# A change to a kernel

A Trainium2 kernel in raw Bass. Each change is traced through the code before it is run; then its result is given, and at the end why.

## The inputs

From the reference program:

~~~python
D_MODEL = 1024
BATCH = 1
SEQ = 512
DEPTH = 1
DEC_BATCH = 1
DEC_SEQ = 32
PAST_LEN = 256
CHUNK = 64
Q_BLOCK = 128
HG_HEADS = 4
HG_KDIM = 128
HG_VDIM = 128
HG_WIDTH = HG_HEADS * HG_KDIM
FOX_HEADS = 8
FOX_HEAD_DIM = 64
FOX_WIDTH = FOX_HEADS * FOX_HEAD_DIM
MIX_WIDTH = HG_WIDTH + FOX_WIDTH
IN_SPLITS = [HG_WIDTH, 2 * HG_WIDTH, 3 * HG_WIDTH, 4 * HG_WIDTH,
             4 * HG_WIDTH + FOX_WIDTH, 4 * HG_WIDTH + 2 * FOX_WIDTH, 4 * HG_WIDTH + 3 * FOX_WIDTH]
IN_COLS = 4 * HG_WIDTH + 3 * FOX_WIDTH + FOX_HEADS
N_EXPERTS = 16
N_GROUPS = 4
EXPERTS_PER_GROUP = N_EXPERTS // N_GROUPS
TOP_K = 2
D_EXPERT = 512
N_MOD = 6
FOX_F_BIAS_INIT = 3.0
EPS = 1e-6
kernel_name = 'hybrid_hgrn2_fox_moe_stream_step'
_drawn_inputs = setup_inputs
def setup_inputs(seed: int = 0) -> dict:
    key = jax.random.key(seed)
    ks = jax.random.split(key, 24)
    f32 = jnp.float32
    def nrm(k, shape, scale=1.0):
        return jax.random.normal(k, shape, f32) * scale
    d_in = D_MODEL ** -0.5
    return {
        'x_prompt': nrm(ks[0], (BATCH, SEQ, D_MODEL)),
        'x_sample': nrm(ks[1], (DEC_BATCH, DEC_SEQ, D_MODEL)),
        'cache_fox_k': nrm(ks[2], (DEPTH, DEC_BATCH, PAST_LEN, FOX_HEADS, FOX_HEAD_DIM)),
        'cache_fox_v': nrm(ks[3], (DEPTH, DEC_BATCH, PAST_LEN, FOX_HEADS, FOX_HEAD_DIM)),
        'cache_fox_logf': jax.nn.log_sigmoid(FOX_F_BIAS_INIT + nrm(ks[4], (DEPTH, DEC_BATCH, PAST_LEN, FOX_HEADS))),
        'state_hgrn': nrm(ks[5], (DEPTH, DEC_BATCH, HG_HEADS, HG_KDIM, HG_VDIM), 0.5),
        'c_prompt': nrm(ks[6], (BATCH, D_MODEL)),
        'c_sample': nrm(ks[7], (DEC_BATCH, D_MODEL)),
        'norm_mix_gain': 1.0 + nrm(ks[8], (DEPTH, D_MODEL), 0.02),
        'norm_ffn_gain': 1.0 + nrm(ks[9], (DEPTH, D_MODEL), 0.02),
        'w_ada': nrm(ks[10], (DEPTH, D_MODEL, N_MOD * D_MODEL), 0.5 * d_in),
        'b_ada': nrm(ks[11], (DEPTH, N_MOD * D_MODEL), 0.02),
        'w_in': nrm(ks[12], (DEPTH, D_MODEL, IN_COLS), d_in),
        'hg_lower_bounds': nrm(ks[13], (DEPTH, HG_WIDTH), 0.1),
        'hg_norm_gain': 1.0 + nrm(ks[14], (DEPTH, HG_WIDTH), 0.02),
        'fox_f_bias': FOX_F_BIAS_INIT + nrm(ks[15], (DEPTH, FOX_HEADS), 0.1),
        'fox_out_gain': 1.0 + nrm(ks[16], (DEPTH, FOX_WIDTH), 0.02),
        'w_out': nrm(ks[17], (DEPTH, MIX_WIDTH, D_MODEL), MIX_WIDTH ** -0.5),
        'w_router': nrm(ks[18], (D_MODEL, N_EXPERTS), d_in),
        'b_router': nrm(ks[19], (N_EXPERTS,), 0.01),
        'w_exp_gate': nrm(ks[20], (DEPTH, N_EXPERTS, D_MODEL, D_EXPERT), d_in),
        'w_exp_up': nrm(ks[21], (DEPTH, N_EXPERTS, D_MODEL, D_EXPERT), d_in),
        'w_exp_down': nrm(ks[22], (DEPTH, N_EXPERTS, D_EXPERT, D_MODEL), D_EXPERT ** -0.5),
        'final_norm_gain': 1.0 + nrm(ks[23], (D_MODEL,), 0.02),
    }
def setup_inputs(seed=0):
    import zlib
    import numpy as np
    out = dict(_drawn_inputs(seed))
    spreads = {}
    factors = {'state_hgrn': 8.0,
     'hg_norm_gain': 28.959,
     'fox_out_gain': 16.862,
     'final_norm_gain': 8.467,
     'norm_ffn_gain': 4.035}
    for name, (base, spread) in spreads.items():
        noise = np.random.default_rng([zlib.crc32(name.encode()), seed]).standard_normal(out[name].shape)
        drawn = base * np.exp(spread * noise) if base else spread * noise
        out[name] = jnp.asarray(drawn.astype(out[name].dtype))
    for name, factor in factors.items():
        out[name] = (out[name] * factor).astype(out[name].dtype)
    return out
~~~

## The kernel

This version passes the check below. Parts that the changes do not touch are left out, as marked.

~~~python
from contextlib import ExitStack
import concourse.bass as bass
from concourse import mybir
F32 = mybir.dt.float32
I32 = mybir.dt.int32
ALU = mybir.AluOpType
ACT = mybir.ActivationFunctionType
AX = mybir.AxisListType
P = 128
D = 1024
KT = D // P
SEQ, NDEC, PAST = 512, 32, 256
TOK = SEQ + NDEC
HALF = TOK // 2
NTILE = 5
ROWS = [P] * 4 + [NDEC]
HGH, HW = 4, 512
FH, FD = 8, 64
NE, NG, EPG = 16, 4, 4
DE = 512
FT = DE // P
ET = 32
CAPT = (TOK + ET - 1) // ET
MAXT = 2 * NE + 2 * TOK // ET
QD = D // 4
EPS = 1e-6
SLOT = 2048
# ... lines 28 to 31 left out
def levels(n):
    return [i for i, half in enumerate(LEVELS) if 2 * half <= n]
def bcast(ap, parts):
    return ap.partition_broadcast(parts)
def build(nc, a, out):
    ctx = ExitStack()
    with ctx:
        def sb(name, shape, dt=F32):
            return ctx.enter_context(nc.sbuf_tensor(name, shape, dt))
# ... lines 41 to 48 stand in the diff
        st = sb("stats", [P, 160])
        bank = [ctx.enter_context(nc.psum_tensor(f"bank{i}", [P, 512], F32)) for i in range(8)]
        def view(t, off, *shape):
            n = 1
            for s in shape:
                n *= s
            v = t[:, off:off + n]
            if len(shape) == 2:
                v = v.rearrange("p (a b) -> p a b", b=shape[1])
# ... lines 58 to 64 stand in the diff
        bb = view(R, 4352, HGH, TOK)
        v_hg = view(R, 6528, NTILE, HW)
        G = view(R, 9088, NTILE, HW)
        v_fox = view(R, 11648, NTILE, HW)
# ... lines 69 to 75 stand in the diff
        kE = [view(t, 4608, HGH, P) for t in (W, xflat)]
        attT = [view(W, 5120 + 512 * n, HGH, P) for n in range(2)]
        squares = view(W, WA + 5632, HGH, P)
        S_sample = view(W, 6144, HGH, P)
        kET = view(W, WA + 5120, HGH, P)
        att6 = view(W, WA + 6144, 2, 6, 32)
        attd = view(W, WA + 6528, HGH, 32)
        S = view(W, WA + 6656, HGH, P)
# ... lines 84 to 107 left out
        kcT = view(hflat, 2 * D, 4, PAST)
# ... lines 109 to 112 left out
        oT = view(W, WA + 6144, 4, P)
        wff = view(W, WA + 7872, KT, FH)
        mod1 = view(R, 0, 2, 2 * D)
# ... lines 116 to 127 stand in the diff
            return nc.dram_tensor(name, shape, dt, kind="Internal").ap()
        mod_d = dram("mod_d", (2, 6 * D))
# ... lines 130 to 135 stand in the diff
            where[name] = len(plan)
            plan.append((name, b, eng))
        grp("cT", 0, "act")
        for i in range(NTILE):
            grp(f"hT{i}0", 2 + 2 * (i % 2), "act")
            grp(f"hT{i}1", 3 + 2 * (i % 2), "act")
# ... lines 142 to 164 left out
        for step, after in reversed(list(zip(range(-1, NTILE), (1, 4, 6, 8, 10, 11)))):
# ... lines 166 to 218 left out
        for i in range(4):
            for c in range(2):
# ... lines 221 to 225 left out
                    if i == 3:
                        grp("r30", 0, "act")
                grp(f"y{i}{c}", 4 + (2 * i + c + 1) % 4, "dve")
        grp("r31", 1, "act")
        grp("lg3", 3, "dve")
        grp("pos", 3, "dve")
        grp("tab", 6, "dve")
        grp("gates", 6, "dve")
        pe_done = sem("pe_done")
        read_out = {"act": sem("act_read_out"), "dve": sem("dve_read_out")}
        rank, before, last = {}, {}, {}
        count = {"act": 0, "dve": 0}
        for name, b, eng in plan:
            count[eng] += 1
            rank[name] = (eng, count[eng])
            before[name] = last.get(b)
            last[b] = name
        def filled(eng, name):
            eng.wait_ge(pe_done, where[name] + 1)
        def taken(eng, name):
            who, n = rank[name]
            eng.wait_ge(read_out[who], n)
        order = {"act": [], "dve": []}
        def read(eng, name, ins):
            assert rank[name] == (eng, len(order[eng]) + 1), name
            order[eng].append(name)
            ins.then_inc(read_out[eng], 1)
# ... lines 253 to 260 left out
        s_w = [sem(f"slot{i}_in") for i in range(8)]
# ... lines 262 to 293 left out
        s_fo = sem("fox_out_ready")
        s_mod1 = sem("mod12_in")
# ... lines 296 to 301 stand in the diff
        s_brt = sem("router_weights_in")
        s_rc = sem("routing_constants_ready")
# ... lines 304 to 307 left out
        s_rd = sem("routing_ready")
        s_dv = sem("dve_step")
# ... lines 310 to 312 left out
        def vlink(dve, ins):
            steps["dve"] += 1
            ins.then_inc(s_dv, 1)
            dve.wait_ge(s_dv, steps["dve"])
# ... lines 317 to 353 left out
        def loaded(eng, name):
            s, value, _, _ = loads[name]
            eng.wait_ge(s_w[s], value)
# ... lines 357 to 363 stand in the diff
        s_idx = sem("index_copied")
# ... lines 365 to 371 left out
        s_yd = sem("down_done")
# ... lines 373 to 382 left out
        T0 = 4 * D
# ... lines 384 to 388 left out
        before4 = view(R, T0 + 160, EPG, EPG)
        gts = view(R, T0 + 240, NTILE, NE)
        t80 = [view(R, T0 + 320 + 80 * n, NTILE, NE) for n in range(6)]
        g20 = [view(R, T0 + 800 + 20 * n, NTILE, NG) for n in range(8)]
        brt = view(R, T0 + 960, NE)
        s5 = [view(R, T0 + 992 + 8 * n, NTILE) for n in range(6)]
        gA, gB = view(R, T0 + 912, NTILE), view(R, T0 + 920, NTILE)
        tri = view(R, T0 + 1072, P)
# ... lines 397 to 406 stand in the diff
        dst = view(R, T0 + 1444, 2 * NTILE)
        dst_i = view(R, T0 + 1454, 2 * NTILE).bitcast(I32)
        tile_i = view(R, T0 + 1072 - 32, 2 * NTILE).bitcast(I32)
        dst_r = view(R, T0 + 976, 2 * NTILE)
        dst_t = view(R, T0 + 1056, 2 * NTILE)
# ... lines 412 to 430 stand in the diff
        s_rg = sem("row_gates_ready")
        s_part = sem("outputs_added")
        s_comb = sem("residual_added")
        s_fsq = sem("final_square")
        s_fin = sem("final_ready")
        s_out = [sem(f"y_out{i}") for i in range(2)]
# ... lines 437 to 448 stand in the diff
                sp.wait_ge(*two_before)
            dst = wexp(par)[piece // 2]
            src = (wg, wu, wd)[piece // 2][:, bass.ds(e, 1), :, :].rearrange("p o k f -> p (o k) f")
            ks = dst.shape[1] // 2
            ks = slice((piece % 2) * ks, (piece % 2 + 1) * ks)
            sp.dma_start(dst[:, ks, :], src[:, ks, :]).then_inc(s_we[par][place % 2], 16)
        def load_x(sp):
            for i in range(4):
                sp.dma_start(x[:, i, :], a["x_prompt"][0, i * P:(i + 1) * P, :]).then_inc(s_x[i], 16)
            sp.dma_start(x[0:NDEC, 4, :], a["x_sample"][0]).then_inc(s_x[4], 16)
        @block.sync
        def _(sp):
# ... lines 461 to 465 left out
            for name, _, _ in ring:
# ... lines 467 to 474 left out
                if name.startswith("ada"):
                    r, k = int(name[3]), int(name[5])
                    sp.dma_start(wslot(name, SLOT)[:, 0, :], w_ada[:, k, r * SLOT:(r + 1) * SLOT]).then_inc(s_w[s], 16)
                elif name.startswith("wo"):
                    k = int(name[2])
                    sp.dma_start(wslot(name, D), w_out[:, 2 * k:2 * k + 2, :]).then_inc(s_w[s], 16)
# ... lines 481 to 483 left out
            def first_pieces(e, places, pieces):
                for place, piece in zip(places, pieces):
                    load_piece(sp, e, place, e, piece, recent.pop(0))
                    recent.append((s_we[e][place % 2], 16 * (place // 2 + 1)))
# ... lines 488 to 513 stand in the diff
                        sp.sem_inc(s_released, 1)
                    if piece == 4:
                        sp.wait_ge(s_yd, done + 1)
                        sp.sem_inc(s_released, 1)
                    if piece < 2:
                        before = (s_we[par - 1][piece], uses * 48 + 48 if par else uses * 48)
# ... lines 520 to 529 stand in the diff
                sp.sem_inc(s_released, 1)
            def load_y(i):
                n = ROWS[i]
                sp.dma_start(ya[i][0:n, :], y_d[i * P:i * P + n, :]).then_inc(s_ya[i], 16)
                sp.dma_start(yb[i][0:n, :], y_d[TOK + i * P:TOK + i * P + n, :]).then_inc(s_ya[i], 16)
            for i in FIN:
                load_y(i)
            for m, i in enumerate(FIN):
                n = ROWS[i]
                sp.wait_ge(s_fin, m + 1)
                sp.dma_start(out["y_prompt"][0, i * P:i * P + n, :] if i < 4 else out["y_sample"][0],
                             ya[i][0:n, :]).then_inc(s_out[m % 2], 16)
# ... lines 542 to 547 left out
        def _(pool):
# ... lines 549 to 554 left out
            g.memset(cpad[:], 0.0).then_inc(s_cpad, 1)
            g.iota(ip, [[0, 32]], base=0, channel_multiplier=1)
            g.iota(it, [[1, 32]], base=0, channel_multiplier=0).then_inc(s_iota, 1)
            bada = a["b_ada"].rearrange("l (r j n) -> r (l j) n", r=3, j=4)
            plink(pool, g.memset(badd, 0.0))
            def bias_rows(r):
                for gi in range(2):
                    pool.dma_start(badd[gi:gi + 97:32, :], bada[r]).then_inc(s_badd, 16)
            def mod_rows(r):
                taken(pool, f"ada{r}")
                for gi in range(2):
                    pool.dma_start(mod_d[gi, r * SLOT:(r + 1) * SLOT].rearrange("(j n) -> j n", j=4),
                                   msb[gi:gi + 97:32, :]).then_inc(s_modw, 16)
# ... lines 568 to 570 left out
            pool.dma_start(hgain, bcast(a["hg_norm_gain"][0], P)).then_inc(s_small, 16)
# ... lines 572 to 576 left out
            for h in range(HGH):
                taken(pool, f"hq{h}1")
                g.tensor_scalar(qs[:, h, :], qs[:, h, :], float(P) ** -0.5, None, ALU.mult).then_inc(s_qs, 1)
# ... lines 580 to 609 left out
            pool.dma_start(out["fox_logf_sample"][0, 0], lfo[0:NDEC, 4, :]).then_inc(s_lout, 16)
            pool.dma_start(ck_d, cf[0:8, 0:SEQ]).then_inc(s_ckw, 16)
            pool.dma_start(cks_d, cf[0:8, SEQ:SEQ + PAST + NDEC]).then_inc(s_ckw, 16)
# ... lines 613 to 617 left out
            pool.dma_start(ckB.rearrange("p h t -> p (h t)"), bcast(ck_d.rearrange("h t -> (h t)"), P)).then_inc(s_ckr, 16)
# ... lines 619 to 627 left out
            pool.dma_start(ckS[0:NDEC].rearrange("p h t -> p (h t)"),
                           bcast(cks_d.rearrange("h t -> (h t)"), NDEC)).then_inc(s_ckr, 16)
            pool.dma_start(fgain, bcast(a["fox_out_gain"][0], P)).then_inc(s_ckr, 16)
# ... lines 631 to 648 left out
            for gi in range(2):
                n = P if gi == 0 else NDEC
                pool.dma_start(mod1[0:n, gi, :], bcast(mod_d[gi, SLOT:2 * SLOT], n)).then_inc(s_mod1, 16)
                pool.dma_start(mod2[0:n, gi, :], bcast(mod_d[gi, 4 * D:5 * D], n)).then_inc(s_mod1, 16)
            pool.dma_start(ngain, bcast(a["norm_ffn_gain"][0], P)).then_inc(s_mod1, 16)
            for gi in range(2):
                pool.dma_start(mrow[16 * gi:16 * gi + 16, :], mod_d[gi, 3 * D:5 * D].rearrange("(r q) -> r q", q=P)).then_inc(s_mrow, 16)
# ... lines 656 to 661 left out
            pool.dma_start(brt, bcast(a["b_router"], P)).then_inc(s_brt, 16)
# ... lines 663 to 668 left out
            g.iota(iota_r, [[0, P // ET], [1, ET]], base=0, channel_multiplier=0, allow_small_or_imprecise_dtypes=True)
            g.iota(quarter_i, [[0, 1]], base=0, channel_multiplier=1)
            g.iota(iota_t, [[1, MAXT + 2]], base=0, channel_multiplier=0, allow_small_or_imprecise_dtypes=True)
            for c in range(2):
                g.iota(entry[:, c * NTILE:(c + 1) * NTILE, 0], [[P, NTILE]], base=-8 * TOK, channel_multiplier=1,
                       allow_small_or_imprecise_dtypes=True)
                ins = g.iota(entry[:, c * NTILE:(c + 1) * NTILE, 1], [[P, NTILE]], base=(c - 8) * TOK, channel_multiplier=1,
                             allow_small_or_imprecise_dtypes=True)
# ... lines 677 to 684 stand in the diff
            last_quarter, last_y = pool.to_reg(4 * TOK - 1), pool.to_reg(8 * TOK - 1)
            h2_quarters = h2_d.rearrange("t (g d) -> (t g) d", g=4)
            y_quarters = y_d.rearrange("t (g d) -> (t g) d", g=4)
            def gather(par):
                pool.sem_inc(s_begun, 1)
                pool.indirect_dma_start(xg[:, par * QD:(par + 1) * QD], None, h2_quarters,
                                        bass.IndirectOffsetOnAxis(ap=gather_rows[par], axis=0),
                                        bounds_check=last_quarter, oob_is_err=False).then_inc(s_gath[par], 16)
            def scatter(par):
                pool.sem_inc(s_begun, 1)
# ... lines 695 to 697 left out
            for n in range(2):
                g.tensor_copy(gather_rows[n], tseq[:, n, 0:1]).then_inc(s_idx, 1)
                pool.wait_ge(s_idx, n + 1)
                gather(n)
            def next_gather(u, par):
                pool.wait_ge(s_xs, u * 2 + (par + 1))
                g.tensor_copy(gather_rows[par], tseq[:, bass.ds(u * 2 + (par + 2), 1), 0]).then_inc(s_idx, 1)
            def next_scatter(u, par):
                if not isinstance(u, int):
                    pool.wait_ge(s_yst[par], u * 16)
                g.tensor_copy(scatter_rows[par], tseq[:, bass.ds(u * 2 + par, 1), 1]).then_inc(s_idx, 1)
# ... lines 709 to 732 left out
            for n in range(2):
                pool.wait_ge(s_gath[n], later_pairs * 16 + 32)
                pool.wait_ge(s_yst[n], later_pairs * 16 + 16)
        @block.scalar
        def _(act):
            A = nc.scalar
# ... lines 739 to 744 left out
            for i in range(NTILE):
# ... lines 746 to 749 left out
                A.activation(h1[0][0:n, :], x[0:n, i, :], ACT.Square, accum_out=st[0:n, i:i + 1]).then_inc(s_ss, 1)
# ... lines 751 to 777 left out
            for h in range(HGH):
# ... lines 779 to 781 left out
                A.activation(ex, ex, ACT.Ln, bias=1.0).then_inc(s_ln, 1)
                act.wait_ge(s_kx, h + 1)
                A.activation(kk[:, h, :], fr, ACT.Exp).then_inc(s_kk, 1)
# ... lines 785 to 798 left out
            def exp_levels(i):
                n = ROWS[i]
                for lv in levels(n):
                    seen["lv"] += 1
                    act.wait_ge(s_lv, seen["lv"])
                    A.activation(X[i % 2][:, lv, :, 0:n], X[i % 2][:, lv, :, 0:n], ACT.Exp).then_inc(s_le, 1)
            def exp_ends(i):
                n = ROWS[i]
                act.wait_ge(s_ke, i + 1)
                A.activation(E[i % 2][:, :, 0:n], bb[:, :, i * P:i * P + n], ACT.Exp).then_inc(s_le, 1)
                A.activation(kE[i % 2][:, :, 0:n], kE[i % 2][:, :, 0:n], ACT.Exp).then_inc(s_le, 1)
# ... lines 810 to 812 left out
            A.activation(ssel[0:8, 0:TOK], ssel[0:8, 0:TOK], ACT.Ln, bias=1.0).then_inc(s_ln, 1)
# ... lines 814 to 816 left out
            for item in schedule:
# ... lines 818 to 822 left out
                if item[0] == "hgrn":
                    i = item[1]
                    if i >= 0:
# ... lines 826 to 833 left out
                        for h in range(HGH):
                            A.activation(squares[0:n, h, :], bank[4][0:n, h * P:(h + 1) * P],
                                         ACT.Square, accum_out=st[0:n, 10 + 4 * i + h:11 + 4 * i + h]).then_inc(s_sq, 1)
                    if i + 2 < NTILE:
                        exp_ends(i + 2)
            def fox_squares(n_q):
# ... lines 840 to 844 left out
                A.activation(osq[0:n, :], foxo[0:n, q, :], ACT.Square, accum_out=st[0:n, 80 + n_q:81 + n_q]).then_inc(s_fq, 1)
            for kind, n_q, q, c in fox:
# ... lines 847 to 850 left out
                if kind == "s":
# ... lines 852 to 855 left out
                    for h in (2 * c, 2 * c + 1):
                        taken(act, f"s{q}{h}")
                        sums = 60 + 8 * (n_q % 2) + h
                        A.activation(pp[buf + h % 2][0:n, 0:L], pp[buf + h % 2][0:n, 0:L], ACT.Exp, bias=st[0:n, 50 + h:51 + h], scale=-1.0,
                                     accum_out=st[0:n, sums:sums + 1]).then_inc(s_pexp, 1)
# ... lines 861 to 872 left out
            for i in range(NTILE):
# ... lines 874 to 877 left out
                read("act", f"m{i}0", A.copy(hT[:, 0:4, i * P:i * P + n],
                                             bank[(0, 2)[i % 2]][:, :].rearrange("p (k t) -> p k t", k=4)[:, :, 0:n]))
            filled(act, "mfT")
            read("act", "mfT", A.copy(mfT, bank[4][:, 0:5 * KT].rearrange("p (r k) -> p r k", k=KT)))
            def square_x2(m):
# ... lines 883 to 889 stand in the diff
                if m == 0 and c == 0:
                    act.wait_ge(s_sout, 32)
                filled(act, f"r{i}{c}")
                read("act", f"r{i}{c}", A.copy(x2T[m % 2][:, 4 * c:4 * c + 4, 0:n],
# ... lines 894 to 902 left out
            A.activation(prb, prb, ACT.Exp).then_inc(s_lex, 1)
            act.wait_ge(s_rd, 1)
            total = act.value_load(base_i[0:1, NE:NE + 1], min_val=2 * NE, max_val=MAXT)
            with act.Fori(0, total) as t:
                act.wait_ge(s_gu, t + 1)
                A.activation(hs, bank[2][:, 0:P], ACT.Silu).then_inc(s_sil, 1)
            for m, i in enumerate(FIN):
                n = ROWS[i]
                if m:
                    act.wait_ge(s_fsq, m)
                if i in psums:
                    act.wait_ge(s_part, i)
                    alink(act, A.activation(jk[0:n, 0:512], bank[psums[i][0]][0:n, :], ACT.Square, accum_out=st[0:n, 100 + m:101 + m]))
# ... lines 916 to 922 stand in the diff
            dve.wait_ge(s_lex, 1)
# ... lines 924 to 947 left out
            vlink(dve, V.memset(msk[32:64, 4, :], 0.0))
            V.memset(msk[64:128, 4, :], 0.0).then_inc(s_mk, 1)
            last_h2()
            dve.wait_ge(s_mk, 1)
            filled(dve, "pos")
            vlink(dve, V.tensor_scalar(cnt_i, bank[3][:, NTILE * NE:(NTILE + 1) * NE], float(ET - 1), None, ALU.add))
            vlink(dve, V.tensor_scalar(cnt_i, cnt_i, -ET, None, ALU.bitwise_and))
            vlink(dve, V.tensor_scalar(tf[1], cnt_i, 1.0 / ET, 2.0, ALU.mult, ALU.max))
            vlink(dve, V.tensor_tensor_scan(tf[2], tf[1], tf[1], 0.0, ALU.add, ALU.bypass))
            vlink(dve, V.tensor_tensor(tf[3], tf[2], tf[1], ALU.subtract))
            vlink(dve, V.tensor_scalar(tf[3], tf[3], float(ET), 1.0, ALU.mult, ALU.add))
            pb = bank[3][:, 0:NTILE * NE].rearrange("p (n e) -> p n e", e=NE)
            read("dve", "pos", V.tensor_tensor(t80[2], pb, tf[3].unsqueeze(1).broadcast_to([P, NTILE, NE]), ALU.add))
            taken(dve, "pos")
            vlink(dve, V.tensor_tensor(t80[2], t80[2], msk, ALU.mult))
            V.tensor_reduce(s5[4], t80[2], AX.X, ALU.max)
# ... lines 964 to 977 left out
            V.tensor_tensor(tile_entry, tile_hot.unsqueeze(3).broadcast_to([P, 2 * NTILE, MAXT + 2, 2]),
                            entry.unsqueeze(2).broadcast_to([P, 2 * NTILE, MAXT + 2, 2]), ALU.mult).then_inc(s_oh, 1)
# ... lines 980 to 1000 left out
            dve.sem_inc(s_rd, 1)
# ... lines 1002 to 1006 left out
        def _(dve):
# ... lines 1008 to 1034 left out
            for i in range(NTILE):
# ... lines 1036 to 1038 left out
                V.tensor_scalar(h1[i % 2][0:n, :], x[0:n, i, :], st[0:n, 5 + i:6 + i], None, ALU.mult).then_inc(s_h1, 1)
# ... lines 1040 to 1126 left out
            V.scalar_tensor_tensor(lf[0:8, SEQ + PAST:], cf[0:8, SEQ:TOK], 0.0, ssel[0:8, SEQ:TOK], ALU.min, ALU.subtract).then_inc(s_lf, 1)
# ... lines 1128 to 1130 left out
            V.tensor_scalar(cf[0:8, :], cf[0:8, :], -float(FD) ** 0.5, None, ALU.mult).then_inc(s_cf, 1)
# ... lines 1132 to 1245 left out
            for i in range(NTILE):
                n, c = ROWS[i], 85 + QT.index(i)
                V.scalar_tensor_tensor(foxo[0:n, i, :], foxo[0:n, i, :], st[0:n, c:c + 1], fgain[0:n, :], ALU.mult, ALU.mult).then_inc(s_fo, 1)
# ... lines 1249 to 1259 left out
            for gi in range(2):
                sc = mfT[:, 2 * gi + 1, :]
# ... lines 1262 to 1264 left out
            for gi in range(2):
                ins = V.tensor_tensor(wrt2[:, gi], wrt, mfT[:, 2 * gi + 1, :].unsqueeze(2).broadcast_to([P, KT, NE]), ALU.mult)
            ins.then_inc(s_wrt2, 1)
            vlink(dve, V.memset(prb, 0.0))
# ... lines 1269 to 1280 stand in the diff
                rstd(st[0:ROWS[i], 95 + i:96 + i], st[0:ROWS[i], 90 + i:91 + i], D)
# ... lines 1282 to 1290 stand in the diff
                filled(dve, f"lg{i}")
                read("dve", f"lg{i}", V.scalar_tensor_tensor(prb[0:n, i, :], bank[3 - m % 2][0:n, 0:NE], st[0:n, 95 + i:96 + i],
# ... lines 1293 to 1307 stand in the diff
            dve.wait_ge(s_x2, 2)
            for m in range(1, NTILE):
# ... lines 1310 to 1317 left out
            dve.wait_ge(s_rd, 1)
            dve.sem_inc(s_he, 1)
            total = dve.value_load(base_i[0:1, NE:NE + 1], min_val=2 * NE, max_val=MAXT)
            def reorder_rows(t, place):
                dve.wait_ge(s_gath[0], t // 2 * 16 + 16)
                if not isinstance(t, int) or t:
                    dve.wait_ge(s_gath[1], (t + 1) // 2 * 16)
                V.tensor_copy(xsort, xg[:, bass.ds(place * QD, QD)].rearrange("p (r b) -> p b r", b=KT)).then_inc(s_xs, 1)
# ... lines 1326 to 1332 left out
            dve.sem_inc(s_ye, 1)
            dve.sem_inc(s_fac, 3)
            later_pairs = dve.value_load(base_i[0:1, NE + 2:NE + 3], min_val=NE - 1, max_val=MAXT // 2 - 1)
            def hidden(t):
                dve.wait_ge(s_gu, t + 1)
                turn_rows(t + 1)
                dve.wait_ge(s_sil, t + 1)
                V.tensor_tensor(he.rearrange("p b r -> p r b"), hs.rearrange("p (r b) -> p r b", b=FT),
                                bank[2][:, P:2 * P].rearrange("p (r b) -> p r b", b=FT), ALU.mult).then_inc(s_he, 1)
                reorder_rows(t + 2, t % 2)
            def turn_hidden(t):
                dve.wait_ge(s_he, t + 2)
                dve.wait_ge(s_yd, t + 1)
                V.transpose(heT.rearrange("p b r -> p (b r)"), he.rearrange("p b r -> p (b r)")).then_inc(s_ht, 1)
                dve.wait_ge(s_ht, t + 1)
            def gate_factors(t):
                V.tensor_copy(st[:, 140:142], row_gate[:, :, bass.ds(t, 1)].rearrange("p g o -> p (g o)")).then_inc(s_fac, 1)
                dve.wait_ge(s_fac, t * 3 + 1)
                V.tensor_scalar(factor, gateF[:, 1, :], st[:, 141:142], None, ALU.mult).then_inc(s_fac, 1)
                dve.wait_ge(s_fac, t * 3 + 2)
                V.scalar_tensor_tensor(factor, gateF[:, 0, :], st[:, 140:141], factor, ALU.mult, ALU.add).then_inc(s_fac, 1)
# ... lines 1354 to 1365 stand in the diff
                turn_hidden(t)
# ... lines 1367 to 1369 left out
            with dve.Fori(5, total) as t:
                hidden(t)
# ... lines 1372 to 1376 left out
            gate_factors(total)
            for n in range(2):
                dve.wait_ge(s_yst[n], later_pairs * 16)
            dve.wait_ge(s_yd, total + 1)
            y_out(total - 1, (total + 1) % 2)
            dve.wait_ge(s_ye, total + 1)
            dve.sem_inc(s_ye, 1)
# ... lines 1384 to 1391 stand in the diff
                                           st[:, 130 + first:130 + stop], ALU.add))
                rstd(st[:, 105 + first:105 + stop], st[:, 100 + first:100 + stop], D)
            def normalise(m):
                i = FIN[m]
                n = ROWS[i]
                if i in psums:
                    for c in range(2):
                        cs = slice(c * 512, c * 512 + 512)
# ... lines 1400 to 1410 stand in the diff
            roots(2, 4)
# ... lines 1412 to 1415 left out
        def fox_values(pe, T, n_q, q, c):
# ... lines 1417 to 1431 left out
        def _(pe):
            T = nc.tensor
# ... lines 1434 to 1660 left out
            def turn_x2(m, c):
                i = FFN[m]
                pe.wait_ge(s_x2, 2 * m + c + 1)
# ... lines 1664 to 1706 left out
                    turn_x2(4, 0)
                project(i, 1, range(4, KT))
# ... lines 1709 to 1714 stand in the diff
            flat = msk6.rearrange("p n e -> p (n e)")
            ends = (NTILE + 1) * NE
            T.matmul(bank[3][:, 0:ends], tri, flat, start=True, stop=False)
# ... lines 1718 to 1728 stand in the diff
                ins = T.matmul(bank[6][:, 0:2 * (MAXT + 2)], row_hot[:, j, :], tile_entry[:, j, :, :].rearrange("p t c -> p (t c)"),
                               start=(j == 0), stop=(j == 2 * NTILE - 1))
            end("tab", ins)
            begin("gates")
            pe.wait_ge(s_tg, 1)
            for gi, blocks in enumerate(((0, 1, 2, 3, 5, 6, 7, 8), (4, 9))):
                for j in blocks:
                    ins = T.matmul(bank[6][:, gi * (MAXT + 2):(gi + 1) * (MAXT + 2)], row_hot[:, j, :], tile_hot[:, j, :],
                                   start=(j == blocks[0]), stop=(j == blocks[-1]))
            end("gates", ins)
            pe.wait_ge(s_rd, 1)
            taken(pe, "tab")
            pe.sem_inc(s_yd, 1)
# ... lines 1742 to 1750 left out
            def down(par, n):
                Wd = wexp(par)[2]
                pe.wait_ge(s_ht, n)
                pe.wait_ge(s_ye, n)
                for f in range(FT):
                    for j in range(4):
                        ins = T.matmul(bank[6][32 * j:32 * j + 32, 0:QD], heT[:, f, :], Wd[:, f, j * QD:(j + 1) * QD],
                                       start=(f == 0), stop=(f == FT - 1))
                ins.then_inc(s_yd, 1)
            def expert(par, e, loads_done, first=False, in_order=True):
                for c in range(2):
                    pe.wait_ge(s_we[par][c], loads_done - 16 * in_order)
                nt = pe.value_load(ntile_i[0:1, bass.ds(e, 1)], min_val=2, max_val=CAPT)
# ... lines 1764 to 1770 stand in the diff
                        pe.sem_inc(s_whole, 1)
# ... lines 1772 to 1785 stand in the diff
                    for src in (ya, yb):
                        ins = T.matmul(bank[b][:, :], ident[:, :], src[i][:, c * 512:(c + 1) * 512], start=False, stop=(src is yb))
                ins.then_inc(s_part, 1)
_INS = ['x_prompt', 'x_sample', 'cache_fox_k', 'cache_fox_v', 'cache_fox_logf', 'state_hgrn', 'c_prompt', 'c_sample',
        'norm_mix_gain', 'norm_ffn_gain', 'w_ada', 'b_ada', 'w_in', 'hg_lower_bounds', 'hg_norm_gain', 'fox_f_bias',
        'fox_out_gain', 'w_out', 'w_router', 'b_router', 'w_exp_gate', 'w_exp_up', 'w_exp_down', 'final_norm_gain']
# ... lines 1792 to 1813 left out
~~~

## The check

Each version is built for the chip and then run in the instruction-level simulator with its race detector on. The run must end, and the outputs must be finite and agree with the reference within bounds. A version can fail by a data race, a semaphore race, a deadlock, NaN or inf, wrong values, a read of memory that it has not written, or a refusal by the build. The simulator fills memory that was never written with NaN and refuses most reads of bytes that still belong to an earlier tile.

## Change 1, to the kernel above

~~~diff
--- before.py
+++ after.py
@@ -41,8 +41,7 @@
         def sem(name):
             return ctx.enter_context(nc.semaphore(name))
         W = sb("weights", [P, 12 * SLOT])
-        x = sb("x", [P, NTILE, D])
-        hT = sb("hT", [P, KT, TOK])
+        XH = sb("x_hT", [P, NTILE * D + KT * TOK])
         R = sb("R", [P, 18560])
         ident = sb("ident", [P, P])
         cpad = sb("cpad", [P, KT, 32])
@@ -58,7 +57,8 @@
             if len(shape) == 3:
                 v = v.rearrange("p (a b c) -> p a b c", b=shape[1], c=shape[2])
             return v
-        hflat = hT[:, :, :].rearrange("p k t -> p (k t)")
+        x, hT = view(XH, 0, NTILE, D), view(XH, NTILE * D, KT, TOK)
+        xflat, hflat = XH[:, 0:NTILE * D], XH[:, NTILE * D:]
         WA = 8 * SLOT
         qs = view(R, 0, HGH, TOK)
         kk = view(R, 2176, HGH, TOK)
@@ -69,7 +69,6 @@
         fqT = view(R, 14208, 4, TOK)
         fkT = view(R, 16384, 4, TOK)
         foxo = v_hg
-        xflat = x[:, :, :].rearrange("p n d -> p (n d)")
         X = [view(t, 0, 7, HGH, P) for t in (W, xflat)]
         E = [view(t, 3584, HGH, P) for t in (W, xflat)]
         qE = [view(t, 4096, HGH, P) for t in (W, xflat)]
@@ -116,12 +115,12 @@
         mod2 = view(W, WA + 4096, 2, D)
         ngain = view(W, WA + 7168, D)
         wrt = view(R, 5776, KT, NE)
-        gt = [view(W, WA + 3072, 512), view(W, WA + 3584, 512)]
+        gt = view(R, 4416, 512)
         mrow = view(R, 6000, P)
         mfT = view(R, 6128, 5, KT)
-        wrt2 = view(R, 6168, 2, KT, NE)
-        shift_lg = view(R, 6424, 2, NE)
-        h2 = [view(R, 6528 + n * D, D) for n in range(NTILE)]
+        wrt2 = view(cpad[:, :, :].rearrange("p k c -> p (k c)"), 0, 2, KT, NE)
+        shift_lg = view(R, 6168, 2, NE)
+        h2 = [view(R, 6272 + n * D, D) for n in range(2)]
         x2T = [view(W, WA + 6144, KT, P), view(W, WA + 7168, KT, P)]
         FFN = [4, 0, 1, 2, 3]
         def dram(name, shape, dt=F32):
@@ -130,6 +129,7 @@
         ck_d = dram("ck_d", (FH, SEQ))
         cks_d = dram("cks_d", (FH, PAST + NDEC))
         h2_d = dram("h2_d", (TOK, D))
+        x2_d = dram("x2_d", (TOK, D))
         y_d = dram("y_d", (2 * TOK, D))
         plan, where = [], {}
         def grp(name, b, eng):
@@ -296,6 +296,10 @@
         s_x2 = sem("x2_half_ready")
         s_x2q = sem("x2_squares_summed")
         s_h2 = sem("h2_ready")
+        s_x2w = sem("x2_stored")
+        s_xsum = sem("x2_in_psum")
+        s_xr = sem("x2_reloaded")
+        s_fing = sem("final_gain_in")
         s_mrow = sem("mod_rows_in")
         s_wrt2 = sem("router_weights_modulated")
         s_h2w = [sem(f"h2_stored{i}") for i in range(2)]
@@ -357,7 +361,7 @@
         def wslot(name, width):
             s, _, n, _ = loads[name]
             return view(W, s * SLOT, n * SLOT // width, width)
-        s_we = [[sem(f"expert_buffer{n}_{c}_in") for c in ("even", "odd")] for n in range(3)]
+        s_we = [[sem(f"expert_buffer{n}_{c}_in") for c in ("even", "odd")] for n in range(4)]
         s_released = sem("memory_released")
         s_whole = sem("expert_whole")
         s_gath = [sem(f"rows_gathered{n}") for n in range(2)]
@@ -397,10 +401,10 @@
         ones = view(R, T0 + 1200, P)
         tf = [view(R, T0 + 1328 + 16 * n, NE) for n in range(4)]
         cnt_i = view(R, T0 + 1392, NE).bitcast(I32)
-        ntile_i = view(R, T0 + 1408, NE).bitcast(I32)
-        base_i = view(R, T0 + 1424, NE + 3).bitcast(I32)
-        gather_rows = [view(R, T0 + 1210 + n, 1).bitcast(I32) for n in range(2)]
-        scatter_rows = [view(R, T0 + 1212 + n, 1).bitcast(I32) for n in range(2)]
+        ntile_i = view(XH, 9100, NE).bitcast(I32)
+        base_i = view(XH, 9120, NE + 3).bitcast(I32)
+        gather_rows = [view(XH, 9140 + n, 1).bitcast(I32) for n in range(2)]
+        scatter_rows = [view(XH, 9142 + n, 1).bitcast(I32) for n in range(2)]
         quarter_i = view(R, T0 + 1050, 1).bitcast(I32)
         quarter = view(R, T0 + 1443, 1)
         quarter_out = view(R, T0 + 1051, 1)
@@ -412,19 +416,20 @@
         entry = view(R, T0 + 1464, 2 * NTILE, 2)
         iota_r = view(R, T0 + 1484, P)
         iota_t = view(R, T0 + 1484 + P, MAXT + 2)
-        tseq = view(R, T0 + 1072, MAXT + 2, 2).bitcast(I32)
+        tseq = view(XH, 8960, MAXT + 2, 2).bitcast(I32)
         row_hot = view(R, 1920, 2 * NTILE, P)
         tile_hot = view(R, 3200, 2 * NTILE, MAXT + 2)
         tile_entry = view(R, 0, 2 * NTILE, MAXT + 2, 2)
         ya = [view(W, 6 * SLOT + n * D, D) for n in range(NTILE)]
         yb = [view(W, 6 * SLOT + (NTILE + n) * D, D) for n in range(NTILE)]
-        gateF = view(hflat, 0, 2, QD)
-        factor = view(hflat, 2 * QD, QD)
-        fing = view(hflat, 2 * D, D)
-        jk = view(hflat, 3 * D, D)
+        gateF = view(XH, 8192, 2, QD)
+        factor = view(XH, 8192 + 2 * QD, QD)
+        xr = {0: view(W, 0, D), 4: view(W, D, D)}
+        fing = view(W, 2 * D, D)
+        jk = view(W, 3 * D, D)
         psums = {1: (0, 1), 2: (3, 5), 3: (4, 7)}
         FIN = [0, 4, 1, 2, 3]
-        row_gate = view(R, 3880, 2, MAXT + 3)
+        row_gate = view(R, 1920, 2, MAXT + 3)
         s_ya = [sem(f"y_rows_in{i}") for i in range(NTILE)]
         s_ph3 = sem("final_in")
         s_tg = sem("tile_gates_ready")
@@ -437,12 +442,13 @@
         wg = a["w_exp_gate"].rearrange("l e (p k) f -> p (l e) k f", p=P)
         wu = a["w_exp_up"].rearrange("l e (p k) f -> p (l e) k f", p=P)
         wd = a["w_exp_down"].rearrange("l e (p k) f -> p (l e) k f", p=P)
-        wmem = [(W, 0), (W, 6 * SLOT), (R, 18560 - 6 * SLOT)]
+        wide_mem = [(W, 0), (W, 6 * SLOT), (R, 18560 - 6 * SLOT), (XH, 0)]
+        down_mem = [(W, 4 * SLOT), (W, 10 * SLOT), (R, 18560 - 2 * SLOT), (R, 18560 - 8 * SLOT)]
         def wexp(par):
-            t, b = wmem[par]
-            return (view(t, b, KT, DE), view(t, b + 2 * SLOT, KT, DE), view(t, b + 4 * SLOT, FT, D))
+            (t, b), (td, bd) = wide_mem[par], down_mem[par]
+            return (view(t, b, KT, DE), view(t, b + 2 * SLOT, KT, DE), view(td, bd, FT, D))
         def wpair(par):
-            t, b = wmem[par]
+            t, b = wide_mem[par]
             return view(t, b, 2, KT, DE)
         def load_piece(sp, par, place, e, piece, two_before):
             if two_before:
@@ -488,26 +494,32 @@
             sp.wait_ge(s_fo, NTILE)
             sp.wait_ge(s_vout, 16 * NTILE)
             first_pieces(0, range(4), (0, 1, 4, 5))
+            first_pieces(1, range(2), (2, 3))
             first_pieces(2, range(3), (5, 4, 3))
+            taken(sp, "m40")
+            taken(sp, "m41")
+            first_pieces(2, (3, 4), (2, 1))
             filled(sp, "y31")
             first_pieces(0, (4, 5), (2, 3))
-            first_pieces(1, (0, 1), (0, 1))
-            sp.wait_ge(s_x2, 2 * NTILE)
-            first_pieces(1, (2, 3), (2, 3))
+            first_pieces(1, (2, 3), (0, 1))
+            first_pieces(3, (0,), (3,))
             filled(sp, "lg3")
-            first_pieces(1, (4,), (5,))
             sp.wait_ge(s_h2, NTILE)
-            first_pieces(1, (5,), (4,))
+            first_pieces(1, (4, 5), (5, 4))
+            sp.wait_ge(s_x2w, 32)
+            sp.wait_ge(s_xsum, 1)
+            first_pieces(3, (1, 2, 3), (2, 0, 1))
             both(sp, s_h2w)
-            sp.wait_ge(s_gath[0], 16)
-            first_pieces(2, range(3, 6), (0, 1, 2))
+            first_pieces(2, (5,), (0,))
             for gi in range(2):
                 for j in range(4):
                     sp.dma_start(gateF[32 * j:32 * j + 32, gi, :], bcast(mod_d[gi, 5 * D + j * QD:5 * D + (j + 1) * QD], 32)).then_inc(s_ph3, 16)
-            sp.dma_start(fing, bcast(a["final_norm_gain"], P)).then_inc(s_ph3, 16)
+            sp.wait_ge(s_rd, 1)
+            taken(sp, "gates")
+            first_pieces(3, (4, 5), (4, 5))
             sp.wait_ge(s_rd, 1)
             def next_expert(par, e, uses):
-                done = sp.value_load(base_i[0:1, bass.ds(e - 2, 1)], min_val=1, max_val=MAXT)
+                done = sp.value_load(base_i[0:1, bass.ds(e - 3, 1)], min_val=1, max_val=MAXT)
                 for piece in range(6):
                     if piece == 0:
                         sp.wait_ge(s_gu, done)
@@ -520,10 +532,15 @@
                     else:
                         before = (s_we[par][piece % 2], uses * 48 + 16 * (piece // 2))
                     load_piece(sp, par, piece, e, piece, before)
-            with sp.Fori(1, NE // 3) as three:
-                for par in range(3):
-                    next_expert(par, three * 3 + par, three)
-            next_expert(0, NE - 1, NE // 3)
+            with sp.Fori(1, NE // 4) as four:
+                for par in range(4):
+                    next_expert(par, four * 4 + par, four)
+            done = sp.value_load(base_i[0:1, NE - 3:NE - 2], min_val=1, max_val=MAXT)
+            sp.wait_ge(s_yd, done + 1)
+            sp.sem_inc(s_released, 1)
+            for i in (0, 4):
+                sp.dma_start(xr[i][0:ROWS[i], :], x2_d[i * P:i * P + ROWS[i], :]).then_inc(s_xr, 16)
+            sp.dma_start(fing, bcast(a["final_norm_gain"], P)).then_inc(s_fing, 16)
             pairs = sp.value_load(base_i[0:1, NE + 1:NE + 2], min_val=NE, max_val=MAXT // 2)
             for n in range(2):
                 sp.wait_ge(s_yst[n], pairs * 16)
@@ -677,8 +694,11 @@
             ins.then_inc(s_rc, 1)
             for m, i in enumerate(FFN):
                 n = ROWS[i]
+                if i in xr:
+                    pool.wait_ge(s_x2, 2 * m + 2)
+                    pool.dma_start(x2_d[i * P:i * P + n, :], x[0:n, i, :]).then_inc(s_x2w, 16)
                 pool.wait_ge(s_h2, m + 1)
-                pool.dma_start(h2_d[i * P:i * P + n, :], h2[i][0:n, :]).then_inc(s_h2w[m % 2], 16)
+                pool.dma_start(h2_d[i * P:i * P + n, :], h2[m % 2][0:n, :]).then_inc(s_h2w[m % 2], 16)
             pool.wait_ge(s_rd, 1)
             later_pairs = pool.value_load(base_i[0:1, NE + 2:NE + 3], min_val=NE - 1, max_val=MAXT // 2 - 1)
             both(pool, s_h2w)
@@ -883,7 +903,9 @@
                 i = FFN[m]
                 n = ROWS[i]
                 act.wait_ge(s_x2, 2 * m + 2)
-                A.activation(h2[i][0:n, :], x[0:n, i, :], ACT.Square, accum_out=st[0:n, 90 + i:91 + i]).then_inc(s_x2q, 1)
+                if m >= 2:
+                    act.wait_ge(s_h2w[m % 2], 16 * (m // 2))
+                A.activation(h2[m % 2][0:n, :], x[0:n, i, :], ACT.Square, accum_out=st[0:n, 90 + i:91 + i]).then_inc(s_x2q, 1)
             def x2_turned(m, c):
                 i = FFN[m]
                 n = ROWS[i]
@@ -916,7 +938,7 @@
                     A.activation(jk[0:n, 512:D], bank[psums[i][1]][0:n, :], ACT.Square, accum_out=st[0:n, 130 + m:131 + m]).then_inc(s_fsq, 1)
                 else:
                     act.wait_ge(s_comb, m + 1)
-                    A.activation(jk[0:n, :], x[0:n, i, :], ACT.Square, accum_out=st[0:n, 100 + m:101 + m]).then_inc(s_fsq, 1)
+                    A.activation(jk[0:n, :], xr[i][0:n, :], ACT.Square, accum_out=st[0:n, 100 + m:101 + m]).then_inc(s_fsq, 1)
         def route(dve, V, last_h2):
             vlink(dve, V.tensor_reduce(s5[0], prb, AX.X, ALU.max))
             V.tensor_tensor(prb, prb, wide(s5[0]), ALU.subtract).then_inc(s_lx, 1)
@@ -1269,12 +1291,12 @@
             def add_output(m, c):
                 i = FFN[m]
                 filled(dve, f"y{i}{c}")
-                read("dve", f"y{i}{c}", V.tensor_tensor(gt[c], bank[4 + (2 * i + c + 1) % 4][:, :],
+                read("dve", f"y{i}{c}", V.tensor_tensor(gt, bank[4 + (2 * i + c + 1) % 4][:, :],
                                                         mod1[:, 0, c * 512:(c + 1) * 512], ALU.mult))
                 taken(dve, f"y{i}{c}")
                 xs = x[:, i, c * 512:(c + 1) * 512]
                 dve.wait_ge(s_x[i], 32)
-                V.tensor_tensor(xs, xs, gt[c], ALU.add).then_inc(s_x2, 1)
+                V.tensor_tensor(xs, xs, gt, ALU.add).then_inc(s_x2, 1)
             def x2_rstd(m):
                 i = FFN[m]
                 dve.wait_ge(s_x2q, m + 1)
@@ -1282,9 +1304,11 @@
             def make_h2(m):
                 i = FFN[m]
                 n, gi = ROWS[i], i // 4
-                vlink(dve, V.scalar_tensor_tensor(h2[i][0:n, :], x[0:n, i, :], st[0:n, 95 + i:96 + i], mod2[0:n, gi, :],
-                                                  ALU.mult, ALU.mult))
-                V.tensor_tensor(h2[i][0:n, :], h2[i][0:n, :], mod1[0:n, gi, D:2 * D], ALU.add).then_inc(s_h2, 1)
+                if m >= 2:
+                    dve.wait_ge(s_h2w[m % 2], 16 * (m // 2))
+                row = h2[m % 2][0:n, :]
+                vlink(dve, V.scalar_tensor_tensor(row, x[0:n, i, :], st[0:n, 95 + i:96 + i], mod2[0:n, gi, :], ALU.mult, ALU.mult))
+                V.tensor_tensor(row, row, mod1[0:n, gi, D:2 * D], ALU.add).then_inc(s_h2, 1)
             def logits(m):
                 i = FFN[m]
                 n, gi = ROWS[i], i // 4
@@ -1293,15 +1317,18 @@
                                                              shift_lg[0:n, gi, :], ALU.mult, ALU.add))
                 taken(dve, f"lg{i}")
             filled(dve, "y40")
-            for j in range(4):
-                ins = V.tensor_tensor(gt[j // 2][0:32, (j % 2) * 256:(j % 2) * 256 + 256], bank[4][32 * j:32 * j + 32, 0:256],
-                                      mod1[0:32, 1, j * 256:(j + 1) * 256], ALU.mult)
-            read("dve", "y40", ins)
             dve.wait_ge(s_x[4], 32)
-            taken(dve, "y40")
             for c in range(2):
+                for j in (2 * c, 2 * c + 1):
+                    ins = V.tensor_tensor(gt[0:32, (j % 2) * 256:(j % 2) * 256 + 256], bank[4][32 * j:32 * j + 32, 0:256],
+                                          mod1[0:32, 1, j * 256:(j + 1) * 256], ALU.mult)
+                if c == 0:
+                    vlink(dve, ins)
+                else:
+                    read("dve", "y40", ins)
+                    taken(dve, "y40")
                 xs = x[0:NDEC, 4, c * 512:(c + 1) * 512]
-                V.tensor_tensor(xs, xs, gt[c][0:NDEC, :], ALU.add).then_inc(s_x2, 1)
+                V.tensor_tensor(xs, xs, gt[0:NDEC, :], ALU.add).then_inc(s_x2, 1)
             filled(dve, "shift_lg")
             read("dve", "shift_lg", V.tensor_copy(shift_lg, bank[2][:, 0:2 * NE].rearrange("p (g e) -> p g e", e=NE)))
             taken(dve, "shift_lg")
@@ -1354,12 +1381,12 @@
                 dve.wait_ge(s_fac, t * 3 + 3)
             def y_out(n, place):
                 V.tensor_tensor(ysb[:, bass.ds(place * QD, QD)], bank[6][:, 0:QD], factor, ALU.mult).then_inc(s_ye, 1)
-            hidden(0)
             filled(dve, "gates")
             read("dve", "gates", V.tensor_copy(row_gate[:, :, 1:], bank[6][:, 0:2 * (MAXT + 2)].rearrange("p (g t) -> p g t", g=2)))
             taken(dve, "gates")
+            hidden(0)
             turn_hidden(0)
-            dve.wait_ge(s_ph3, 144)
+            dve.wait_ge(s_ph3, 128)
             for t in range(1, 5):
                 hidden(t)
                 gate_factors(t)
@@ -1384,8 +1411,8 @@
             def add_outputs(i):
                 n = ROWS[i]
                 dve.wait_ge(s_ya[i], 32)
-                vlink(dve, V.tensor_tensor(x[0:n, i, :], x[0:n, i, :], ya[i][0:n, :], ALU.add))
-                V.tensor_tensor(x[0:n, i, :], x[0:n, i, :], yb[i][0:n, :], ALU.add).then_inc(s_comb, 1)
+                vlink(dve, V.tensor_tensor(xr[i][0:n, :], xr[i][0:n, :], ya[i][0:n, :], ALU.add))
+                V.tensor_tensor(xr[i][0:n, :], xr[i][0:n, :], yb[i][0:n, :], ALU.add).then_inc(s_comb, 1)
             def roots(first, stop):
                 dve.wait_ge(s_fsq, stop)
                 vlink(dve, V.tensor_tensor(st[:, 100 + first:100 + stop], st[:, 100 + first:100 + stop],
@@ -1400,11 +1427,13 @@
                         ins = V.scalar_tensor_tensor(ya[i][0:n, cs], bank[psums[i][c]][0:n, :], st[0:n, 105 + m:106 + m], fing[0:n, cs],
                                                      ALU.mult, ALU.mult)
                 else:
-                    ins = V.scalar_tensor_tensor(ya[i][0:n, :], x[0:n, i, :], st[0:n, 105 + m:106 + m], fing[0:n, :],
+                    ins = V.scalar_tensor_tensor(ya[i][0:n, :], xr[i][0:n, :], st[0:n, 105 + m:106 + m], fing[0:n, :],
                                                  ALU.mult, ALU.mult)
                 ins.then_inc(s_fin, 1)
+            dve.wait_ge(s_xr, 32)
             add_outputs(0)
             add_outputs(4)
+            dve.wait_ge(s_fing, 16)
             roots(0, 2)
             normalise(0)
             normalise(1)
@@ -1709,6 +1738,12 @@
             router(4, 0)
             turn_x2(4, 1)
             router(4, 1)
+            pe.wait_ge(s_x2, 2 * NTILE)
+            for i, places in psums.items():
+                for c, b in enumerate(places):
+                    taken(pe, last[b])
+                    ins = T.matmul(bank[b][:, :], ident[:, :], x[:, i, c * 512:(c + 1) * 512], start=True, stop=False)
+            ins.then_inc(s_xsum, 1)
             begin("pos")
             pe.wait_ge(s_mk, 1)
             pe.wait_ge(s_rc, 1)
@@ -1718,11 +1753,6 @@
             for j in range(1, NTILE + 1):
                 ins = T.matmul(bank[3][:, j * NE:ends], ones, flat[:, 0:ends - j * NE], start=False, stop=(j == NTILE))
             end("pos", ins)
-            pe.wait_ge(s_x2, 2 * NTILE)
-            for i, places in psums.items():
-                for c, b in enumerate(places):
-                    taken(pe, last[b])
-                    ins = T.matmul(bank[b][:, :], ident[:, :], x[:, i, c * 512:(c + 1) * 512], start=True, stop=False)
             begin("tab")
             pe.wait_ge(s_oh, 1)
             for j in range(2 * NTILE):
@@ -1764,7 +1794,7 @@
                 base = pe.value_load(base_i[0:1, bass.ds(e, 1)], min_val=0, max_val=MAXT)
                 gate_up(par, base)
                 if not first:
-                    down((par + 2) % 3, base)
+                    down((par + 3) % 4, base)
                 if in_order:
                     for c in range(2):
                         pe.wait_ge(s_we[par][c], loads_done)
@@ -1772,14 +1802,13 @@
                 with pe.Fori(1, nt) as i:
                     gate_up(par, base + i)
                     down(par, base + i)
-            for par in range(3):
+            for par in range(4):
                 expert(par, par, 48, first=(par == 0), in_order=False)
-            with pe.Fori(1, NE // 3) as three:
-                for par in range(3):
-                    expert(par, three * 3 + par, three * 48 + 48)
-            expert(0, NE - 1, (NE // 3 + 1) * 48)
+            with pe.Fori(1, NE // 4) as four:
+                for par in range(4):
+                    expert(par, four * 4 + par, four * 48 + 48)
             total = pe.value_load(base_i[0:1, NE:NE + 1], min_val=2 * NE, max_val=MAXT)
-            down(0, total)
+            down(3, total)
             for i, places in psums.items():
                 pe.wait_ge(s_ya[i], 32)
                 for c, b in enumerate(places):
~~~

### Trace

1. Hunks in diff order.
 - `x` and `hT` become views of one tensor `XH` of 9472 floats.
 - `gt` becomes one buffer at R 4416, `wrt2` moves into `cpad`, `shift_lg` moves to R 6168, and `h2` shrinks to two rows at R 6272.
 - DRAM `x2_d` and semaphores `s_x2w`, `s_xsum`, `s_xr` and `s_fing` are added, and `s_we` grows to four buffers.
 - `ntile_i`, `base_i`, `gather_rows`, `scatter_rows`, `tseq`, `gateF` and `factor` move to XH 8192 and above. `xr`, `fing` and `jk` go to W 0..4096, and `row_gate` goes to R 1920.
 - `wmem` splits into `wide_mem` and `down_mem` with four buffers.
 - The SP preload order, the loop over experts, and the reload of x2 rows change.
 - Pool stores x2 rows 4 and 0. ACT and DVE gain waits on `s_h2w`.
 - The y40 code is split by half, and the read of `gates` moves before `hidden(0)`.
 - On PE, the identity matmuls of x into PSUM move before `begin("pos")`. The expert loops go to modulus 4.

2. Space. `XH` is 5*1024 + 8*544 = 9472, the same sum as the old two tensors. MAXT is 32 + 34 = 66, so `tseq` is 8960..9096, `ntile_i` 9100..9116, `base_i` 9120..9139 and the row indices 9140..9143. `gateF` is 8192..8704 and `factor` ends at 8960. Wide buffer 3 is XH 0..8192. No two of these overlap.

3. Down buffer 3 is R 2176..6272. It covers the routing constants and `tile_hot` (3200..3880). Its load follows `sp.wait_ge(s_rd, 1)` and `taken(sp, "gates")`. The gates read needs `filled(dve, "gates")`, so PE has left `row_hot` and `tile_hot` by then. `row_gate` takes 2*69 = 138 floats, 1920..2058, below 2176. The loop's other buffers (`xg`, `ysb`, `he`) are defined in lines left out.

4. `wrt2` in `cpad` needs 2*8*16 = 256 floats, and `cpad` has 8*32 = 256. The write follows `mfT`, which depends on all modulation rows from DRAM, hence on the ada matmuls. It fits and is late enough by the printed lines.

5. Does the two-row `h2` hold? For m = 2, ACT and DVE wait for `s_h2w[0]` >= 16, for m = 3 `s_h2w[1]` >= 16, and for m = 4 `s_h2w[0]` >= 32. Each value is exactly the earlier stores in that slot. Piece 0 of buffer 2 (R 6272..8320) follows `both(sp, s_h2w)`.

6. A single `gt`: the add reads `gt`, and the next `add_output` writes it; `add_output` itself has no own-completion wait between. This is a write after read on one in-order engine. The Trainium skill (VectorE, on DRAIN) calls a same-engine read-after-write unsafe, and here that pair is covered by `taken` or `vlink`. It does not say that a write after read needs a semaphore. A residual doubt remains.

7. Counts of the four buffers. Buffer 1 gets places 0,1 | 2,3 | 4,5. Buffer 2 gets 0,1,2 | 3,4 | 5. Buffer 3 gets 0 | 1,2,3 | 4,5. Every semaphore reaches 48, matching `expert(par, par, 48, ...)`. In the loop e runs 4..15. The previous tenant is e-4, whose tiles end at `base_i[e - 3]`. `s_we[-1]` is buffer 3 with `uses * 48`. The previous buffer `(par + 3) % 4` and the final `down(3, total)` agree with 16 experts.

8. The x2 rows. Pool stores rows 4 and 0 after `s_x2`, giving `s_x2w` = 32. SP waits for that and for `s_xsum` before loading over XH 0..6144. Reload goes to W 0..2048 after `s_yd` >= `base_i[13]` + 1, when expert 12, the last tenant of buffer 0, is finished. DVE waits for `s_xr` 32 and `s_fing` 16. `s_ph3` now has eight transfers, 128.

9. The moved PE block. The new order is `pe.wait_ge(s_x2, 2 * NTILE)`, then for each bank of `psums` the call `taken(pe, last[b])` and a matmul, then `begin("pos")`. The table is unchanged: `psums = {1: (0, 1), 2: (3, 5), 3: (4, 7)}`. Which group is `last[3]`?

10. `last` is filled while the whole plan is walked, with `last[b] = name`. The plan ends with `grp("lg3", 3, "dve")`, `grp("pos", 3, "dve")`, `grp("tab", 6, "dve")` and `grp("gates", 6, "dve")`. So `last[3]` is "pos", not "lg3". The diff changes neither the plan nor `psums`.

11. By hand on PE: tile 1 uses banks 0 and 1, whose last groups precede this point (r31 for bank 1). Then tile 2, c = 0, b = 3 executes `taken(pe, "pos")`. This waits for `read_out["dve"]` to reach the rank of pos, call it n.

12. Can the count reach n another way? `read` asserts that DVE reads come in rank order, and each adds 1, so the n-th increment is the pos read itself. In `route` that read stands behind `filled(dve, "pos")`, which waits for `pe_done` >= `where["pos"] + 1`. That increment comes from `end("pos", ins)`, which PE reaches only after the moved block. PE waits for DVE, and DVE waits for PE.

13. In the old order `end("pos", ins)` came before `taken(pe, "pos")`, so the same wait was met. The move inverts it. Pool, ACT and SP cannot help: SP stands at `sp.wait_ge(s_xsum, 1)`, ACT at `s_rd`, and none of them increments the DVE read count.

14. Even without that wait, the order would be wrong. The pos matmul with `start=True` on bank 3, columns 0..95, would overwrite the x sums of tile 2 there and clear the bank's written-bits. On the chip that would give wrong values, but it lies behind the block and is never reached.

15. Weighing: the deadlock of steps 10 to 12 is certain on every schedule. The write after read on `gt` comes earlier in time but is only a doubt, on an in-order engine. The forecast is that PE stops at `taken(pe, "pos")` before the pos matmuls, DVE stops at `filled(dve, "pos")`, and the run never ends.

Verdict before the run: it deadlocks (chance of passing: 3 in 100).

### Result

The version failed with a data race.

~~~text
RaceCondition: Single-core race (core 0)
WRITE(R) without proper synchronization with prior op READ(R) which is DVE instruction #514, but this WRITE is only synchronized with DVE instructions through #513.
Prior Instruction I-2257 : DVE TensorTensor wait:S[dve_step]>=138 out=[dt.float32@x_hT_set+4096:[[9472, 32], [1, 512]]] in=[dt.float32@x_hT_set+4096:[[9472, 32], [1, 512]], dt.float32@R_set+4416:[[18560, 32], [1, 512]]] op=AluOpType.add  update:S[x2_half_ready]++1
Current Instruction I-2258 : DVE TensorTensor out=[dt.float32@R_set+4416:[[18560, 32], [1, 256]]] in=[dt.float32@bank4_set+32768:[[512, 32], [1, 256]], dt.float32@R_set+2560:[[18560, 32], [1, 256]]] op=AluOpType.mult 
~~~

## Trying a fix

Step 6's doubt is this fault: `y40`'s c = 1 product, I-2258, rewrites R 4416 while I-2257, DVE #514, may still read it; sync reaches #513. `add_output` itself has no own-completion wait before its product either. Waiting on the add's own `s_x2` supplies completion. Steps 10 to 12's deadlock is mended also.

~~~diff
--- before.py
+++ after.py
@@ -1292,4 +1292,5 @@
                 i = FFN[m]
                 filled(dve, f"y{i}{c}")
+                dve.wait_ge(s_x2, 2 * m + c)
                 read("dve", f"y{i}{c}", V.tensor_tensor(gt, bank[4 + (2 * i + c + 1) % 4][:, :],
                                                         mod1[:, 0, c * 512:(c + 1) * 512], ALU.mult))
@@ -1320,4 +1321,6 @@
             dve.wait_ge(s_x[4], 32)
             for c in range(2):
+                if c:
+                    dve.wait_ge(s_x2, c)
                 for j in (2 * c, 2 * c + 1):
                     ins = V.tensor_tensor(gt[0:32, (j % 2) * 256:(j % 2) * 256 + 256], bank[4][32 * j:32 * j + 32, 0:256],
@@ -1739,10 +1742,4 @@
             turn_x2(4, 1)
             router(4, 1)
-            pe.wait_ge(s_x2, 2 * NTILE)
-            for i, places in psums.items():
-                for c, b in enumerate(places):
-                    taken(pe, last[b])
-                    ins = T.matmul(bank[b][:, :], ident[:, :], x[:, i, c * 512:(c + 1) * 512], start=True, stop=False)
-            ins.then_inc(s_xsum, 1)
             begin("pos")
             pe.wait_ge(s_mk, 1)
@@ -1754,4 +1751,10 @@
                 ins = T.matmul(bank[3][:, j * NE:ends], ones, flat[:, 0:ends - j * NE], start=False, stop=(j == NTILE))
             end("pos", ins)
+            pe.wait_ge(s_x2, 2 * NTILE)
+            for i, places in psums.items():
+                for c, b in enumerate(places):
+                    taken(pe, last[b])
+                    ins = T.matmul(bank[b][:, :], ident[:, :], x[:, i, c * 512:(c + 1) * 512], start=True, stop=False)
+            ins.then_inc(s_xsum, 1)
             begin("tab")
             pe.wait_ge(s_oh, 1)
~~~

Before each reuse of `gt`, DVE waits for 1 add in `y40`, then for 2 * m + c adds, the count just reached if calls follow PE's order. With the sums after `end("pos", ins)`, `taken(pe, "pos")` can be met, and `s_xsum` still holds back the overwrites of x. A call order in left-out lines, or a race in the many reused regions, remains the main risk. A pass is somewhat more likely than not. Chance of passing: 62 in 100.

The patched version passed the check.

The pass confirms that the run ends without the race; it was not on a chip. No run tested a hunk alone, so the deadlock and the need for the `add_output` wait stay unproven by run, and that wait's count guesses at left-out calls. The patch cures the fault but gives up the early x sums, which again follow "pos". Giving "pos" bank 6, outside `psums`, with its matmuls and reads moved there too, might have kept them early.

## Why change 1 failed

The rule that decides, borne out by the message and the runs, is that a VectorE write after a VectorE compute instruction's read of the same bytes needs an explicit drain or a wait that covers the reader's completion: on the reader itself, or on something ordered after that completion. Before the change, `gt[0]` and `gt[1]` held the two halves. Where calls of `add_output` alternated halves, `taken` on the other half's product came after the add and before its buffer's next use; after the `y40` adds, `taken(dve, "shift_lg")` did the same. Harm on a chip is unclear.

The trace in hindsight. Step 6 reached the hazard but left it open as "A residual doubt remains", and step 15 ranked it as "only a doubt, on an in-order engine". Queue order was allowed to stand in for completion. The step also named only `add_output` and did not walk the y40 loop, the first reuse.

Printed code showed the answer: the c = 0 add ends in `then_inc(s_x2, 1)`, and only `vlink` on the preceding product stands before the next write.

The cycle of steps 9 to 13 lies later, and the failing run stopped before it could show. The patched version removes it by putting the sums back behind `end("pos", ins)`.

To carry over. When two alternating scratch buffers are merged into one, check that a wait or an explicit drain before the next write covers the last reader's completion, directly or through something ordered after it, even on one engine; a wait on the instruction before that reader does not cover it.
